# A change to a kernel

A Trainium2 kernel in raw Bass. Each change is traced through the code before it is run; then its result is given, and at the end why.

## The inputs

From the reference program:

~~~python
D_MODEL = 2048
BATCH = 1
SEQ = 256
DEPTH = 2
HEAD_DIM = 128
N_HEADS = 8
N_KV_HEADS = 2
IDX_HEADS = 16
IDX_DIM = 64
MAX_TOPK = 256
Q_BLOCK = 128
CONV_CH = 512
CONV_WIDTH = 31
MEM_LEN = 256
MEM_HEADS = 4
FFN_DIM = 4 * D_MODEL
ROPE_THETA = 500000.0
ROT_FRACTION = 4
N_BRANCH = 3
EPS = 1e-6
ATTN_DIM = N_HEADS * HEAD_DIM
KV_DIM = N_KV_HEADS * HEAD_DIM
MEM_DIM = MEM_HEADS * HEAD_DIM
SPLITS = (ATTN_DIM, KV_DIM, KV_DIM, IDX_HEADS * IDX_DIM, IDX_DIM, IDX_HEADS,
          2 * CONV_CH, MEM_DIM, N_BRANCH * D_MODEL)
N_IN = sum(SPLITS)
kernel_name = "hybrid_dsa_conformer_memory_gated_block"
_drawn_inputs = setup_inputs
def setup_inputs(seed: int = 0) -> dict:
    key = jax.random.key(seed)
    ks = jax.random.split(key, 32)
    def nrm(k, shape, fan_in, extra=1.0):
        return jax.random.normal(k, shape, jnp.float32) * (fan_in ** -0.5) * extra
    def gain(k, shape):
        return 1.0 + 0.1 * jax.random.normal(k, shape, jnp.float32)
    def bias(k, shape):
        return 0.02 * jax.random.normal(k, shape, jnp.float32)
    res_scale = (2 * DEPTH) ** -0.5
    x = jax.random.normal(ks[0], (BATCH, SEQ, D_MODEL), jnp.float32)
    mem = jax.random.normal(ks[1], (BATCH, MEM_LEN, D_MODEL), jnp.float32)
    offsets = jax.random.randint(ks[2], (BATCH, 1), 0, 1024, dtype=jnp.int32)
    positions = offsets + jnp.arange(SEQ, dtype=jnp.int32)[None, :]
    return {
        "x": x,
        "mem": mem,
        "positions": positions,
        "norm1_g": gain(ks[3], (DEPTH, D_MODEL)),
        "w_in": nrm(ks[4], (DEPTH, D_MODEL, N_IN), D_MODEL),
        "q_norm_g": gain(ks[5], (DEPTH, HEAD_DIM)),
        "k_norm_g": gain(ks[6], (DEPTH, HEAD_DIM)),
        "mem_norm_g": gain(ks[7], (DEPTH, D_MODEL)),
        "w_mem_kv": nrm(ks[8], (DEPTH, D_MODEL, 2 * MEM_DIM), D_MODEL),
        "mq_norm_g": gain(ks[9], (DEPTH, HEAD_DIM)),
        "mk_norm_g": gain(ks[10], (DEPTH, HEAD_DIM)),
        "conv_in_b": bias(ks[11], (DEPTH, 2 * CONV_CH)),
        "conv_w": nrm(ks[12], (DEPTH, CONV_WIDTH, CONV_CH), CONV_WIDTH),
        "conv_b": bias(ks[13], (DEPTH, CONV_CH)),
        "conv_ln_g": gain(ks[14], (DEPTH, CONV_CH)),
        "conv_ln_b": bias(ks[15], (DEPTH, CONV_CH)),
        "gate_b": bias(ks[16], (DEPTH, N_BRANCH * D_MODEL)),
        "w_attn_o": nrm(ks[17], (DEPTH, ATTN_DIM, D_MODEL), ATTN_DIM),
        "w_mem_o": nrm(ks[18], (DEPTH, MEM_DIM, D_MODEL), MEM_DIM),
        "w_conv_o": nrm(ks[19], (DEPTH, CONV_CH, D_MODEL), CONV_CH),
        "conv_o_b": bias(ks[20], (DEPTH, D_MODEL)),
        "w_out": nrm(ks[21], (DEPTH, D_MODEL, D_MODEL), D_MODEL, res_scale),
        "norm2_g": gain(ks[22], (DEPTH, D_MODEL)),
        "w_up": nrm(ks[23], (DEPTH, D_MODEL, FFN_DIM), D_MODEL),
        "w_down": nrm(ks[24], (DEPTH, FFN_DIM, D_MODEL), FFN_DIM, res_scale),
    }
def setup_inputs(seed=0):
    import zlib
    import numpy as np
    out = dict(_drawn_inputs(seed))
    spreads = {}
    factors = {'q_norm_g': 6.547,
     'k_norm_g': 6.44,
     'mem_norm_g': 8.0,
     'mq_norm_g': 8.0,
     'mk_norm_g': 8.0,
     'conv_in_b': 8.0,
     'conv_b': 5.302,
     'conv_ln_b': 8.0,
     'gate_b': 8.0,
     'conv_o_b': 7.017}
    for name, (base, spread) in spreads.items():
        noise = np.random.default_rng([zlib.crc32(name.encode()), seed]).standard_normal(out[name].shape)
        drawn = base * np.exp(spread * noise) if base else spread * noise
        out[name] = __import__('jax').numpy.asarray(drawn.astype(out[name].dtype))
    for name, factor in factors.items():
        out[name] = (out[name] * factor).astype(out[name].dtype)
    return out
~~~

## The kernel

This version passes the check below. Parts that the changes do not touch are left out, as marked.

~~~python
from contextlib import ExitStack
import numpy as np
import concourse.bass as bass
from concourse import mybir
F32 = mybir.dt.float32
F32R = mybir.dt.float32r
I32 = mybir.dt.int32
ALU = mybir.AluOpType
ACT = mybir.ActivationFunctionType
AX_X = mybir.AxisListType.X
P = 128
LAYERS = 2
SEQ = 256
T = SEQ // P
D = 2048
KT = D // P
HEAD = 128
HEADS, KV_HEADS, MEM_HEADS = 8, 2, 4
IDX_HEADS, IDX_DIM = 16, 64
TOPK = 64
CONV = 512
TAPS = 31
FFN = 4 * D
# ... lines 24 to 30 stand in the diff
V0 = K0 + KV_HEADS * HEAD
# ... lines 32 to 37 left out
IKW = IDX_DIM + IDX_HEADS
FRONT = 11
UNITS = 8
CHUNKS = 4
# ... lines 42 to 47 stand in the diff
TWO_PI = 6.283185307179586
# ... lines 49 to 53 left out
UNSEEN = -(2.0 ** 127)
# ... lines 55 to 63 stand in the diff
INDEX_PAIR_AT = [49, 50, 51, 52, 54, 55, 56, 57]
SEEN = [slice(SEQ, SEQ + P), slice(0, SEQ)]
SEEN_KEYS = SEQ + P
CONV_IN_FILL = [21, 22]
# ... lines 68 to 79 stand in the diff
    f += [(n, "norm", CB - 1, t) for t, n in enumerate(NORM_FILL)]
# ... lines 81 to 85 left out
    f += [(n, "mq", t, 0) for t, n in enumerate(MQ_FILL)]
# ... lines 87 to 94 stand in the diff
def fills_until(name):
# ... lines 96 to 102 stand in the diff
MASK_FREE = 62
# ... lines 104 to 107 left out
FRONT_DMAS = 7
FREQ_A = [float(np.float32(THETA) ** (np.float32(-2.0 * i) / np.float32(2 * HALF_A))) for i in range(HALF_A)]
# ... lines 110 to 116 stand in the diff
           "glu_here": 1, "glu_tanh": 1, "glu_done": 1, "pad_ready": 1, "conv_tap": TAPS, "conv_added": TAPS - 1,
# ... lines 118 to 128 left out
    def now(self, name):
        return self.n[name]
    def next(self, name, by=1):
        self.n[name] += by
        self.counted.add(name)
        return self.n[name]
    def fill(self, name):
        b = self.bank
        self.bank = 1 - b
        self.next(f"tp{b}")
        self.mark[name] = (b, self.n[f"tp{b}"])
        return b
    def emptied(self, name):
        b, k = self.mark[name]
        return b, k + 1
# ... lines 144 to 147 left out
def build(nc, x, mem, positions, norm1_g, w_in, q_norm_g, k_norm_g, mem_norm_g, w_mem_kv, mq_norm_g,
# ... lines 149 to 151 left out
    with ctx:
        kb = 1024
        base = (nc.sbuf_base + 31) // 32 * 32
        ctx.enter_context(nc.sbuf_tensor("arena", [P, nc.sbuf_usable_end - base - 64], mybir.dt.uint8))
        def at(name, shape, offset, dt=F32):
            n = 4
            for s in shape[1:]:
                n *= s
            assert base + offset + n <= nc.sbuf_usable_end, name
            return nc.alloc_sbuf_tensor_at(name, shape, dt, offset=base + int(offset))
        raw = at("raw", [P, CHUNKS, 4, COL], 0)
        hi = at("hi", [P, 4, 2, COL], 32 * kb, F32R)
        lo = at("lo", [P, 4, 2, COL], 48 * kb, F32R)
# ... lines 165 to 168 left out
        B = 96 * kb
        mqT = at("mqT", [P, MEM_HEADS, SEQ], B)
        attn_pT = at("attn_pT", [P, 2, T, SEQ], B)
        q_tok = at("q_tok", [P, T, HEADS, HEAD], B + 4 * kb)
# ... lines 173 to 179 stand in the diff
        iqT = at("iqT", [P, IDX_HEADS // 2, SEQ], X + 8 * kb)
        mask = at("mask", [P, SEEN_KEYS], X)
# ... lines 182 to 185 left out
        S = 144 * kb
        W = S + 6 * kb
# ... lines 188 to 193 stand in the diff
        mq_tok = at("mq_tok", [P, T, MEM_HEADS, HEAD], W + 12 * kb)
# ... lines 195 to 204 left out
        index = at("index", [P, SEEN_KEYS], S + 28 * kb)
# ... lines 206 to 222 left out
        def keep(name, shape, dt=F32):
            tensor = at(name, shape, small[0], dt)
            n = 4
            for s in shape[1:]:
                n *= s
            small[0] += (n + 31) // 32 * 32
            assert small[0] <= S + 6 * kb
            return tensor
# ... lines 231 to 245 left out
        mem_sum = keep("mem_sum", [P, T, CB])
        mean_sq = keep("mean_sq", [P, 3, T])
        rstd = keep("rstd", [P, 3, T])
        head_sum = keep("head_sum", [P, 8])
# ... lines 250 to 258 stand in the diff
        ROWS = [(G_MK, mk_tok[:, :, :, :], MEM_HEADS), (G_MQ, mq_tok[:, :, :, :], MEM_HEADS),
                (G_KV, kv_tok[:, :, :, :], KV_HEADS),
                (G_Q0, q_tok[:, :, 0:4], 4), (G_Q1, q_tok[:, :, 4:8], 4)]
        acc = ctx.enter_context(nc.psum_tensor("acc", [P, 2, T, COL], F32))
# ... lines 263 to 269 stand in the diff
            return ctx.enter_context(nc.semaphore(name))
        landed = [sem(f"landed{c}") for c in range(CHUNKS)]
        hi_ready = sem("hi_ready")
        lo_ready = sem("lo_ready")
        unit_done = sem("unit_done")
        acc_free = [sem(f"acc_free{i}") for i in range(2)]
        tp_full = sem("tp_full")
# ... lines 277 to 279 left out
        sc_free = [sem(f"sc_free{i}") for i in range(2)]
        dve_step = sem("dve_step")
        act_step = sem("act_step")
        pool_step = sem("pool_step")
# ... lines 284 to 287 left out
# ... lines 288 to 294 stand in the diff
        parked = sem("parked")
        x_back = sem("x_back")
        out_done = sem("out_done")
        squared = sem("squared")
        mean_ready = sem("mean_ready")
        rstd_ready = sem("rstd_ready")
        scaled = sem("scaled")
# ... lines 302 to 313 left out
        conv_added = sem("conv_added")
# ... lines 315 to 324 left out
        exps = sem("exps")
        inv_ready = sem("inv_ready")
# ... lines 327 to 333 left out
# ... lines 334 to 340 stand in the diff
                 "y_tanh_ready",
                 "swish_done", "rows_here", "head_mean", "rows_ready", "logits", "exps",
# ... lines 343 to 348 stand in the diff
# ... lines 349 to 355 left out
# ... lines 356 to 361 stand in the diff
# ... lines 362 to 369 left out
        def width_of(g):
            return IKW if g == G_IKW else COL
        block = ctx.enter_context(nc.Block())
        @block.sync
        def _(sp):
            here = Place(["unit"])
            def load(c, source):
                sp.wait_ge(lo_ready, here.next("unit", 2))
                sp.sem_inc(waited, 1)
# ... lines 379 to 388 stand in the diff
                            load(c, v_in[l, c, :, :, bass.ds(GATE0 + i * D + cb * COL, COL)])
# ... lines 390 to 409 left out
        def _(pe):
# ... lines 411 to 415 left out
            def unit(u, a_hi, a_lo, kts, w, pair, first, last):
                if first:
                    pe.wait_ge(acc_free[pair], here.next(f"acc{pair}"))
                pe.wait_ge(lo_ready, here.next("unit") + 8)
                for dk, kt in enumerate(kts):
                    for t in range(T):
                        o = acc[:, pair, t, 0:w]
                        a1, a2 = a_hi[:, kt, t * P:(t + 1) * P], a_lo[:, kt, t * P:(t + 1) * P]
                        w1, w2 = hi[:, u % 4, dk, 0:w], lo[:, u % 4, dk, 0:w]
                        pe.matmul(o, a1, w1, start=first and dk == 0, stop=False)
                        pe.matmul(o, a1, w2, start=False, stop=False)
                        mm = pe.matmul(o, a2, w1, start=False, stop=last and dk == 1)
                mm.then_inc(unit_done, 1)
            def fill(name, tiles):
                b = here.fill(name)
                pe.wait_ge(tp_free[b], here.now(f"tp{b}"))
                if tiles[0].shape[0] < P:
                    pe.sem_inc(waited, 1)
                for i, tile in enumerate(tiles):
                    k, m = tile.shape
                    mm = pe.transpose(tp[0:m, b, i, 0:k], tile, ident[0:k, 0:k])
                mm.then_inc(tp_full, 1)
            def emptied(*names):
                for name in names:
                    b, value = here.emptied(name)
                    pe.wait_ge(tp_free[b], value)
# ... lines 442 to 445 left out
            def norm_fill(b, t):
                if t == 0:
                    pe.wait_ge(scaled, here.next("scaled"))
                fill(("norm", b, t), [xg[:, b % 2, t, k * P:(k + 1) * P] for k in range(4)])
            def norm_fills(m):
# ... lines 451 to 464 stand in the diff
                mm.then_inc(unit_done, 1)
            def scores(bank, j):
                h = j - MEM_HEADS
                pe.wait_ge(sc_free[bank], here.next(f"sc{bank}"))
# ... lines 469 to 499 left out
            def side(n):
                for _, what, i, j in [f for f in FILLS if f[0] == n]:
# ... lines 502 to 512 left out
# ... lines 513 to 519 stand in the diff
                    elif what == "iq":
# ... lines 521 to 548 left out
# ... lines 549 to 557 stand in the diff
# ... lines 558 to 574 left out
            def merge(first):
                for m in range(4 * UNITS):
                    if m < 24:
                        g, u = divmod(m, UNITS)
                        unit(u, hT_hi, hT_lo, (2 * u, 2 * u + 1), COL, (1, 0, 1)[g], u == 0,
                             u == UNITS - 1)
                    elif m < 26:
                        if first and m == 24:
                            emptied(("conv_row", 1, 0))
                        u = m - 24
                        unit(m % 8, cT_hi, cT_lo, (2 * u, 2 * u + 1), COL, 0, u == 0, u == 1)
                    elif m < 28:
                        if first and m == 26:
                            emptied(("o", MEM_HEADS - 1, 0))
                        u = m - 26
                        unit(m % 8, moT_hi, moT_lo, (2 * u, 2 * u + 1), COL, 1, u == 0, u == 1)
                    else:
                        u = m - 28
                        if first:
                            emptied(("o", MEM_HEADS + 2 * u + 1, 0))
                        unit(m % 8, oT_hi, oT_lo, (2 * u, 2 * u + 1), COL, 0, u == 0, u == 3)
                    if first:
                        side(FRONT * UNITS + m)
                    else:
                        merged_fill(m - 7)
# ... lines 600 to 629 left out
            for b in range(CB - 1):
                for t in range(T):
# ... lines 632 to 649 stand in the diff
                    merge(False)
# ... lines 651 to 661 left out
        def _(act):
            here = Place(NAMES)
            def alone():
                act.sem_inc(waited, 1)
            def split(u, w):
                c = u // 2
                if u % 2 == 0:
                    if u == 0:
                        here.next("group")
                    act.wait_ge(landed[c], here.now("group") * 16)
                act.wait_ge(unit_done, here.next("unit"))
                act.activation(hi[:, u % 4, :, 0:w], raw[:, c, 2 * (u % 2):2 * (u % 2) + 2, 0:w],
                               ACT.Copy).then_inc(hi_ready, 1)
# ... lines 675 to 682 left out
            def square_sum(source, sums):
                if here.now("squared"):
                    act.wait_ge(squared, here.now("squared"))
                here.next("squared")
                act.activation(sc[:, 1].rearrange("p t s -> p (t s)"), source, ACT.Square,
                               accum_out=sums).then_inc(squared, 1)
# ... lines 689 to 696 left out
            def conv_tap_product(k):
# ... lines 698 to 710 left out
                if k == TAPS - 1:
# ... lines 712 to 718 stand in the diff
# ... lines 719 to 751 left out
                    elif what == "p":
                        if i < MEM_HEADS:
                            take(name, mem_pT[:, i % 2].rearrange("p k (t s) -> p (k t) s", t=T))
                        else:
# ... lines 756 to 766 stand in the diff
                for i, g in enumerate((G_IQ0, G_IQ1)):
                    if n == IQ_TAKEN[i]:
# ... lines 769 to 785 stand in the diff
                    if j >= 2:
                        act.wait_ge(relu_used, here.next("relu_used"))
                    act.activation(relu[:, j % 2], sc_seen[:, :, 0:SEEN_KEYS], ACT.Relu).then_inc(relu_ready, 1)
# ... lines 789 to 795 left out
                if n == GLU_TANH:
                    act.wait_ge(glu_here, here.next("glu_here"))
                    act.activation(glu_g[:, :, :], glu_g[:, :, :], ACT.Tanh, scale=0.5).then_inc(glu_tanh, 1)
                for t in range(T):
                    if n - t in ROWS_TAKEN:
                        k = ROWS_TAKEN.index(n - t)
# ... lines 802 to 808 stand in the diff
                                act.wait_ge(head_mean, here.next("head_mean"))
                        act.activation(squares[:, t, 0:heads * HEAD], acc[:, PAIR[g], t, 0:heads * HEAD],
                                       ACT.Square, scale=rstd[:, kind, t:t + 1])
                        ins = act.activation(dest[:, t].rearrange("p h d -> p (h d)"), acc[:, PAIR[g], t],
                                             ACT.Copy, scale=rstd[:, kind, t:t + 1])
                        if t == T - 1:
                            ins.then_inc(rows_here, 1)
                            act.wait_ge(rows_here, here.next("rows_here"))
                            act.sem_inc(acc_free[PAIR[g]], 1)
# ... lines 818 to 844 stand in the diff
                    act.activation(y_tanh[:, :, :], y_tok[:, :, :], ACT.Tanh, scale=0.5).then_inc(y_tanh_ready, 1)
            def merged_take(t, cols):
                if t in range(T):
                    act.wait_ge(tp_full, here.next("fill"))
                    alone()
# ... lines 850 to 860 stand in the diff
                        i = GATE_TANH.index(m)
                        act.wait_ge(gate_in, here.next("gate_in"))
                        act.activation(gates[:, i], gates[:, i], ACT.Tanh, scale=0.5).then_inc(gate_tanh, 1)
            def x_squares(b):
                act.wait_ge(scaled, here.next("scaled"))
# ... lines 866 to 898 left out
            act.activation(cos[:, :, :], fold[:, :, :], ACT.Sin, scale=-1.0,
                           bias=half_pi[:, 0:1]).then_inc(act_step, 1)
# ... lines 901 to 905 left out
# ... lines 906 to 916 stand in the diff
# ... lines 917 to 923 left out
        def _(dve):
# ... lines 925 to 934 left out
            def alone():
                dve.sem_inc(waited, 1)
            def split(u, w):
                dve.wait_ge(hi_ready, here.next("unit"))
                dve.tensor_tensor(lo[:, u % 4, :, 0:w], raw[:, u // 2, 2 * (u % 2):2 * (u % 2) + 2, 0:w],
                                  hi[:, u % 4, :, 0:w].bitcast(F32), ALU.subtract).then_inc(lo_ready, 1)
# ... lines 941 to 970 left out
            def block_done(e):
                dve.wait_ge(unit_done, origin[0] + e + 5)
# ... lines 973 to 979 left out
            def select_round(r):
# ... lines 981 to 989 left out
# ... lines 990 to 1016 stand in the diff
# ... lines 1017 to 1032 left out
                    means(0, sq_sum)
# ... lines 1034 to 1042 stand in the diff
                    if j == 0:
# ... lines 1044 to 1061 left out
                    here.next("score")
# ... lines 1063 to 1075 stand in the diff
                    ins.then_inc(glu_here, 1)
                    dve.wait_ge(glu_here, here.next("glu_here"))
                    dve.sem_inc(acc_free[PAIR[G_GLUG]], 1)
# ... lines 1079 to 1090 left out
                if n - T in ROWS_TAKEN:
                    k = ROWS_TAKEN.index(n - T)
                    _, dest, heads = ROWS[k]
                    dve.wait_ge(rows_here, here.next("rows_here"))
                    if k > 0:
                        dve.wait_ge(rows_ready, here.next("rows_ready"))
# ... lines 1097 to 1112 stand in the diff
# ... lines 1113 to 1130 left out
            def attention_merge(e):
                block_done(e)
                link(dve.scalar_tensor_tensor(gates[:, 0], gates[:, 0], 1.0, acc[:, 0], ALU.add, ALU.mult))
                dve.sem_inc(acc_free[0], 1)
                dve.tensor_tensor(merged[:, :, :], merged[:, :, :], gates[:, 0], ALU.add).then_inc(merged_ready, 1)
            def merged_low(t, cols):
                if t in range(T):
# ... lines 1138 to 1148 stand in the diff
                            attention_merge(-1)
# ... lines 1150 to 1233 left out
            for l in range(LAYERS):
# ... lines 1235 to 1252 stand in the diff
                    merged_low(m - 7, slice(KT - 4, KT))
                    if m == 4:
                        attention_merge(-1)
                    if m in X_BLOCK_DONE:
                        b = X_BLOCK_DONE.index(m)
                        if b == 0:
                            dve.wait_ge(x_back, here.next("x_back", 16))
                        add_block(b, (1, 0)[b % 2], 8 * b + 7)
                    x_side(m)
                for qu in range(FFN // D):
                    origin[0] = here.now("unit")
                    mlp(qu == 0, qu == FFN // D - 1 and l < LAYERS - 1)
                here.next("rstd_ready", 2)
                here.layer_done()
            origin[0] = here.now("unit")
            add_block(CB - 1, 0, -1)
        @block.gpsimd
        def _(pool):
            here = Place(NAMES)
            def link(ins):
                ins.then_inc(pool_step, 1)
                pool.wait_ge(pool_step, here.next("pool_step"))
                alone()
            def alone():
                pool.sem_inc(waited, 1)
# ... lines 1278 to 1289 left out
            def root(kind):
                pool.wait_ge(mean_ready, here.next("mean_ready"))
# ... lines 1292 to 1307 stand in the diff
                    alone()
                    link(pool.tensor_scalar(iw[:, :, :], ikw_tok[:, :, IDX_DIM:IKW], IDX_SCALE, None, ALU.mult))
# ... lines 1310 to 1319 stand in the diff
                    pool.wait_ge(acc_free[pair], here.now(f"acc{pair}") + 3)
                    alone()
                    rotate(iq_tok[:, :, 8 * i:8 * i + 8], HALF_I, HALF_A).then_inc(iq_turned, 1)
                if n - T in ROWS_TAKEN:
                    k = ROWS_TAKEN.index(n - T)
                    _, dest, heads = ROWS[k]
# ... lines 1326 to 1391 left out
            for l in range(LAYERS):
                pool.dma_start(tap_rows[0:TAPS, :], conv_w[l]).then_inc(front_in, 16)
                pool.dma_start(tap_rows[TAPS:TAPS + 1, :], conv_b[l].unsqueeze(0)).then_inc(front_in, 16)
                pool.dma_start(glu_b[:, :, :], rows(v_glu_b[l])).then_inc(front_in, 16)
                for i, g in enumerate((q_norm_g, k_norm_g, mq_norm_g, mk_norm_g)):
                    pool.dma_start(head_gain[:, i], rows(g[l])).then_inc(front_in, 16)
                pool.wait_ge(squared, here.now("squared") + T * CB)
# ... lines 1399 to 1404 stand in the diff
# ... lines 1405 to 1449 left out
~~~

## The check

Each version is built for the chip and then run in the instruction-level simulator with its race detector on. The run must end, and the outputs must be finite and agree with the reference within bounds. A version can fail by a data race, a semaphore race, a deadlock, NaN or inf, wrong values, a read of memory that it has not written, or a refusal by the build. The simulator fills memory that was never written with NaN and refuses most reads of bytes that still belong to an earlier tile.

## Change 1, to the kernel above

~~~diff
--- before.py
+++ after.py
@@ -24,7 +24,6 @@
 EPS = 1e-6
 COL = 512
 CB = D // COL
-SCALE = float(HEAD) ** -0.5
 IDX_SCALE = float(IDX_DIM) ** -0.5 * float(IDX_HEADS) ** -0.5
 Q0 = 0
 K0 = Q0 + HEADS * HEAD
@@ -42,6 +41,14 @@
 (G_GLUA, G_GLUG, G_IQ0, G_IKW, G_IQ1, G_MK, G_MV, G_MQ, G_KV, G_Q0, G_Q1) = range(FRONT)
 PAIR = {g: 1 - i % 2 for i, g in enumerate(
     (G_GLUA, G_GLUG, G_IQ0, G_IQ1, G_MK, G_MV, G_MQ, G_KV, G_Q0, G_Q1))}
+FRONT_CHUNKS = []
+for g in range(FRONT):
+    if g == G_IQ0:
+        FRONT_CHUNKS += [(h, c) for c in range(CHUNKS) for h in (G_IQ0, G_IKW)]
+    elif g != G_IKW:
+        FRONT_CHUNKS += [(g, c) for c in range(CHUNKS)]
+FRONT_UNITS = [(g, 2 * c + i) for g, c in FRONT_CHUNKS for i in range(2)]
+LAST = {g: n for n, (g, u) in enumerate(FRONT_UNITS) if u == UNITS - 1}
 GROUPS = FRONT + 4 * CB + CB + 2 * FFN // COL
 HALF_A, HALF_I = HEAD // 4 // 2, IDX_DIM // 4 // 2
 THETA = 500000.0
@@ -55,9 +62,9 @@
 TAKEN = -1.5 * 2.0 ** 127
 BIG = 1e30
 NORM_FILL = [2, 3]
-MEM_FILL = [[17, 18, 19, 20], [36, 37, 38, 39]]
+MEM_FILL = [[17, 18, 19, 20], [13, 14, 15, 16]]
+MEM_ORDER = [1, 0]
 TAPS_FILL = 6
-MEM_LOAD = 8
 IKW_FILL = [36, 37]
 IK_FILL = 44
 IQ_FILL = [[41, 42], [48, 49]]
@@ -68,12 +75,12 @@
 MK_FILL = [57, 58]
 MQ_FILL = [73, 74]
 K_FILL = [81, 82]
-Q_FILL = [[90, 91], [96, 98]]
+Q_FILL = [[87, 88], [95, 97]]
 CONV_OUT_FILL = [93, 95]
 CONV_ROW_FILL = [108, 109]
-HEAD_AT = [79, 81, 83, 85, 92, 94, 96, 98, 101, 103, 105, 107]
+HEAD_AT = [77, 80, 83, 86, 91, 93, 95, 97, 99, 101, 103, 105]
 TOPK_AT = 62
-TAP_AT = [27, 29] + [33 + 2 * k for k in range(TAPS - 2)]
+TAP_AT = [27 + 2 * k for k in range(TAPS)]
 def front_fills():
     f = [(TAPS_FILL, "taps", 0, 0), (IK_FILL, "ik", 0, 0)]
     f += [(n, "ikw", t, 0) for t, n in enumerate(IKW_FILL)]
@@ -87,8 +94,8 @@
     f += [(Q_FILL[h][t], "q", h, t) for h in range(2) for t in range(T)]
     f += [(n, "conv_out", t, 0) for t, n in enumerate(CONV_OUT_FILL)]
     f += [(n, "conv_row", t, 0) for t, n in enumerate(CONV_ROW_FILL)]
-    f += [(b + 6, "p", j, 0) for j, b in enumerate(HEAD_AT)]
-    f += [(b + (9 if j < MEM_HEADS else 8), "o", j, 0) for j, b in enumerate(HEAD_AT)]
+    f += [(b + 7, "p", j, 0) for j, b in enumerate(HEAD_AT)]
+    f += [(b + 10, "o", j, 0) for j, b in enumerate(HEAD_AT)]
     return sorted(f)
 FILLS = front_fills()
 EMPTY_AFTER = 4
@@ -96,7 +103,7 @@
     return [f[1:] for f in FILLS].index(name) + 1
 IKW_TAKEN, IQ_TAKEN = 35, [33, 43]
 X_SQUARES, X_MEAN = 5, 6
-MEM_SQUARES, MEM_SCALED, MEM_MEAN = [16, 33], [17, 34], 35
+MEM_SQUARES, MEM_SCALED, MEM_MEAN = [9, 10], [10, 11], 12
 GLU_A_TAKEN, GLU_G_TAKEN, GLU_TANH = 12, 19, 20
 ROWS_TAKEN = [52, 68, 76, 83, 91]
 MV_TAKEN = 60
@@ -110,7 +117,7 @@
 FREQ_I = [float(np.float32(THETA) ** (np.float32(-2.0 * i) / np.float32(2 * HALF_I))) for i in range(HALF_I)]
 A_LAYER = {"group": GROUPS, "unit": GROUPS * UNITS, "acc0": 35, "acc1": 35, "fill": 112, "tp0": 56, "tp1": 56,
            "tp_hi": 78, "score": 20, "sc0": 15, "sc1": 14, "squared": 24, "x_new": 20,
-           "dve_step": 84, "pool_step": 47, "gain_in": 48, "mem_in": 32, "front_in": 16 * FRONT_DMAS,
+           "dve_step": 84, "pool_step": 47, "gain_in": 48, "mem_in0": 16, "mem_in1": 16, "front_in": 16 * FRONT_DMAS,
            "ln_in": 32, "bias_in": 32 * CB, "parked": 32, "x_back": 16, "mean_ready": 3, "rstd_ready": 3,
            "scaled": 10, "ik_here": 2, "ikwT_here": 1, "ik_turned": 1, "iq_turned": 2,
            "relu_ready": IDX_HEADS // 2, "relu_used": IDX_HEADS // 2, "causal_done": 2, "chosen": 1,
@@ -173,7 +180,7 @@
         qT = at("qT", [P, HEADS, SEQ], B + 12 * kb)
         kv_tok = at("kv_tok", [P, T, 2 * KV_HEADS, HEAD], B + 20 * kb)
         kT = at("kT", [P, KV_HEADS, SEQ], B + 24 * kb)
-        s_buf = at("s_buf", [P, 3, T, SEQ], B + 26 * kb)
+        s_buf = at("s_buf", [P, 3 * T * SEQ], B + 26 * kb)
         X = 128 * kb
         x_tok = at("x_tok", [P, T, D], X)
         iq_tok = at("iq_tok", [P, T, IDX_HEADS, IDX_DIM], X)
@@ -188,6 +195,7 @@
         xg = at("xg", [P, 2, T, COL], W)
         wide = at("wide", [P, D], W)
         gain = at("gain", [P, D], W + 8 * kb)
+        wide_2 = at("wide_2", [P, D], S + 22 * kb)
         mk_tok = at("mk_tok", [P, T, MEM_HEADS, HEAD], W)
         mkT = at("mkT", [P, MEM_HEADS, SEQ], W + 4 * kb)
         mv_tok = at("mv_tok", [P, T, MEM_HEADS, HEAD], W + 8 * kb)
@@ -250,9 +258,9 @@
         head_rstd = keep("head_rstd", [P, 8])
         iw = keep("iw", [P, T, IDX_HEADS])
         top8 = keep("top8", [P, T, 8])
-        neg_max = keep("neg_max", [P, 3, T])
-        p_sum = keep("p_sum", [P, 3, T])
-        p_inv = keep("p_inv", [P, 3, T])
+        neg_max = keep("neg_max", [P, 4, T])
+        p_sum = keep("p_sum", [P, 4, T])
+        p_inv = keep("p_inv", [P, 4, T])
         bn = keep("bn", [P, T, 6])
         mean_var = keep("mean_var", [P, T, 2])
         ln_rstd = keep("ln_rstd", [P, T])
@@ -263,7 +271,6 @@
         tp = ctx.enter_context(nc.psum_tensor("tp", [P, 2, 4, P], F32))
         sc = ctx.enter_context(nc.psum_tensor("sc", [P, 2, T, SEQ], F32))
         sc_seen = sc[:, :, :, :].rearrange("p a t s -> p a (t s)")
-        s_seen = s_buf[:, :, :, :].rearrange("p r t s -> p r (t s)")
         p_seen = attn_pT[:, :, :, :].rearrange("p a k s -> p a (k s)")
         x_park = nc.dram_tensor("x_park", (T, P, D), F32, kind="Internal").ap()
         def sem(name):
@@ -288,7 +295,7 @@
         pos_in = sem("pos_in")
         ikwT_here = sem("ikwT_here")
         gain_in = sem("gain_in")
-        mem_in = sem("mem_in")
+        mem_in = [sem(f"mem_in{t}") for t in range(T)]
         front_in = sem("front_in")
         ln_in = sem("ln_in")
         bias_in = sem("bias_in")
@@ -334,7 +341,7 @@
         hid_ready = sem("hid_ready")
         NAMES = ["group", "unit", "acc0", "acc1", "fill", "tp0", "tp1", "tp_hi", "score", "sc0", "sc1",
                  "dve_step", "act_step", "pool_step",
-                 "gain_in", "mem_in", "front_in", "ln_in", "bias_in", "parked", "x_back", "squared",
+                 "gain_in", "mem_in0", "mem_in1", "front_in", "ln_in", "bias_in", "parked", "x_back", "squared",
                  "mean_ready", "rstd_ready", "scaled", "ik_here", "ik_turned", "iq_turned",
                  "relu_ready", "relu_used", "causal_done", "chosen", "glu_here", "glu_tanh", "glu_done",
                  "pad_ready", "conv_tap", "conv_added", "ln_stat", "ln_root", "ln_done", "ln_scaled",
@@ -343,6 +350,7 @@
                  "inv_ready", "probs", "gate_in", "gate_tanh", "bias_used", "merged_ready",
                  "x_new", "ikwT_here", "hid_relu", "hid_ready"]
         chunked = {"p": P, "k": 4}
+        mem_rows = [wide, wide_2]
         v_in = w_in.rearrange("l (c k p) n -> l c p k n", **chunked)
         v_mem = w_mem_kv.rearrange("l (c k p) n -> l c p k n", **chunked)
         v_ao = w_attn_o.rearrange("l (c k p) n -> l c p k n", **chunked)
@@ -356,6 +364,13 @@
         x_rows = x.rearrange("b (t p) d -> p (b t) d", p=P)
         mem_tokens = mem.rearrange("b (t p) d -> (b t) p d", p=P)
         out_tokens = out.rearrange("b (t p) d -> (b t) p d", p=P)
+        def head_rows(j):
+            h = j - MEM_HEADS
+            if h < 0:
+                return s_buf[:, T * SEQ * (j % 3):T * SEQ * (j % 3 + 1)]
+            return s_buf[:, SEEN_KEYS * ((h + 2) % 4):SEEN_KEYS * ((h + 2) % 4 + 1)]
+        def head_row(j, t):
+            return head_rows(j)[:, slice(t * SEQ, (t + 1) * SEQ) if j < MEM_HEADS else SEEN[t]]
         def rows(row, parts=P):
             return row.partition_broadcast(parts)
         def over(ap, axis, n):
@@ -379,10 +394,9 @@
                 sp.dma_start(raw[:, c, :, 0:source.shape[-1]], source).then_inc(landed[c], 16)
             sp.wait_ge(x_in[1], 16)
             for l in range(LAYERS):
-                for g in range(FRONT):
+                for q, (g, c) in enumerate(FRONT_CHUNKS):
                     view, c0, w = FRONT_SRC[g]
-                    for c in range(CHUNKS):
-                        load(c, view[l, c, :, :, c0:c0 + w])
+                    load(q % CHUNKS, view[l, c, :, :, c0:c0 + w])
                 for cb in range(CB):
                     for i in range(3):
                         for c in range(CHUNKS):
@@ -451,14 +465,14 @@
                 for b, n in enumerate(X_BLOCK_DONE):
                     if m - n + 2 in range(T):
                         norm_fill(b, m - n + 2)
-            def ikw_unit(u, first, last):
+            def ikw_unit(s, u, first, last):
                 if first:
                     pe.wait_ge(sc_free[0], here.next("sc0"))
                 pe.wait_ge(lo_ready, here.next("unit") + 8)
                 for dk in range(2):
                     kt = 2 * u + dk
                     o = sc[0:IKW, 0, 0, :]
-                    w1, w2 = hi[:, u % 4, dk, 0:IKW], lo[:, u % 4, dk, 0:IKW]
+                    w1, w2 = hi[:, s % 4, dk, 0:IKW], lo[:, s % 4, dk, 0:IKW]
                     pe.matmul(o, w1, hT_hi[:, kt], start=first and dk == 0, stop=False)
                     pe.matmul(o, w2, hT_hi[:, kt], start=False, stop=False)
                     mm = pe.matmul(o, w1, hT_lo[:, kt], start=False, stop=last and dk == 1)
@@ -513,7 +527,7 @@
                     elif what == "mem":
                         if j == 0:
                             pe.wait_ge(scaled, here.next("scaled"))
-                        fill(name, [wide[:, k * P:(k + 1) * P] for k in range(4 * j, 4 * j + 4)])
+                        fill(name, [mem_rows[i][:, k * P:(k + 1) * P] for k in range(4 * j, 4 * j + 4)])
                     elif what == "ik":
                         pe.wait_ge(ik_turned, here.next("ik_turned"))
                         fill(name, [ik_twice[:, t].rearrange("p a d -> p (a d)") for t in range(T)])
@@ -549,9 +563,9 @@
                     elif what == "p":
                         pe.wait_ge(probs, here.next("probs"))
                         if i < MEM_HEADS:
-                            tiles = [s_buf[:, i % 3, t, k * P:(k + 1) * P] for k in range(T) for t in range(T)]
+                            tiles = [head_row(i, t)[:, k * P:(k + 1) * P] for k in range(T) for t in range(T)]
                         else:
-                            tiles = [s_seen[:, i % 3, k * P:(k + 1) * P] for k in (1, 2, 0)]
+                            tiles = [head_rows(i)[:, k * P:(k + 1) * P] for k in (1, 2, 0)]
                         fill(name, tiles)
                     elif what == "o":
                         head_output(i)
@@ -632,18 +646,18 @@
                     norm_fill(b, t)
             for l in range(LAYERS):
                 for n in range(FRONT * UNITS):
-                    g, u = divmod(n, UNITS)
+                    g, u = FRONT_UNITS[n]
                     if n == 0:
                         emptied_before(2)
                     if n == 6:
                         emptied(("norm", CB - 1, 0), ("norm", CB - 1, 1))
                     if g == G_MK and u % 2 == 0:
-                        emptied(("mem", 1, u // 2))
+                        emptied(("mem", 1, u // 2), ("mem", 0, u // 2))
                     a = (bT_hi, bT_lo) if g in (G_MK, G_MV) else (hT_hi, hT_lo)
                     if g == G_IKW:
-                        ikw_unit(u, u == 0, u == UNITS - 1)
+                        ikw_unit(n, u, u == 0, u == UNITS - 1)
                     else:
-                        unit(u, *a, (2 * u, 2 * u + 1), COL, PAIR[g], u == 0, u == UNITS - 1)
+                        unit(n, *a, (2 * u, 2 * u + 1), COL, PAIR[g], u == 0, u == UNITS - 1)
                     side(n)
                 merge(True)
                 for c in range(1, CB):
@@ -712,7 +726,7 @@
                     here.next("conv_added", 2)
             def block_done(e):
                 act.wait_ge(unit_done, origin[0] + e + 5)
-            def side(n):
+            def side(n, l):
                 for _, what, i, j in [f for f in FILLS if f[0] + EMPTY_AFTER == n]:
                     name = (what, i, j)
                     cols = slice(i * P, (i + 1) * P)
@@ -756,11 +770,13 @@
                             take(name, p_seen[:, i % 2, 0:SEEN_KEYS].rearrange("p (b s) -> p b s", s=P), n=3)
                     elif what == "o":
                         o = moT_hi[:, i] if i < MEM_HEADS else oT_hi[:, i - MEM_HEADS]
+                        if i == 0:
+                            act.wait_ge(conv_added, here.now("conv_added"))
                         take_high(name, o.rearrange("p (t s) -> p t s", t=T), n=2)
                 if n == X_SQUARES:
                     x_squares(CB - 1)
                 if n == IKW_TAKEN:
-                    block_done(G_IKW * UNITS + 7)
+                    block_done(LAST[G_IKW])
                     act.activation(ikwT[:, :], sc[0:IKW, 0, 0, :], ACT.Copy).then_inc(ikwT_here, 1)
                     act.wait_ge(ikwT_here, here.next("ikwT_here"))
                     act.sem_inc(sc_free[0], 1)
@@ -769,17 +785,18 @@
                         if i == 0:
                             act.wait_ge(parked, here.next("parked", 32))
                             act.wait_ge(rstd_ready, here.next("rstd_ready"))
-                        block_done(g * UNITS + 7)
+                        block_done(LAST[g])
                         for t in range(T):
                             ins = act.activation(iq_tok[:, t, 8 * i:8 * i + 8, :].rearrange("p h d -> p (h d)"),
                                                  acc[:, PAIR[g], t], ACT.Copy, scale=rstd[:, 0, t:t + 1])
                         ins.then_inc(acc_free[PAIR[g]], 1)
                 if n in MEM_SQUARES:
-                    act.wait_ge(mem_in, here.next("mem_in", 16))
-                    t = MEM_SQUARES.index(n)
+                    t = MEM_ORDER[MEM_SQUARES.index(n)]
                     here.next("scaled")
-                    for b in range(CB):
-                        square_sum(wide[:, b * COL:(b + 1) * COL], mem_sum[:, t, b:b + 1])
+                    if l == 0:
+                        act.wait_ge(mem_in[t], here.next(f"mem_in{t}", 16))
+                        for b in range(CB):
+                            square_sum(mem_rows[t][:, b * COL:(b + 1) * COL], mem_sum[:, t, b:b + 1])
                 if n - EMPTY_AFTER in INDEX_PAIR_AT:
                     j = INDEX_PAIR_AT.index(n - EMPTY_AFTER)
                     act.wait_ge(sc_full, here.next("score"))
@@ -802,7 +819,7 @@
                         g, dest, heads = ROWS[k]
                         kind = 1 if g == G_MK else 0
                         if t == 0:
-                            block_done(g * UNITS + 7)
+                            block_done(LAST[g])
                             if k == 0:
                                 act.wait_ge(rstd_ready, here.next("rstd_ready"))
                             else:
@@ -818,27 +835,27 @@
                             if k == len(ROWS) - 1:
                                 here.next("head_mean")
                 if n == MV_TAKEN:
-                    block_done(G_MV * UNITS + 7)
+                    block_done(LAST[G_MV])
                     for t in range(T):
                         ins = act.activation(mv_tok[:, t].rearrange("p h d -> p (h d)"), acc[:, PAIR[G_MV], t],
                                              ACT.Copy, scale=rstd[:, 1, t:t + 1])
                     ins.then_inc(acc_free[PAIR[G_MV]], 1)
                 if n - 5 in HEAD_AT:
                     j = HEAD_AT.index(n - 5)
-                    r = j % 3
                     act.wait_ge(logits, here.next("logits"))
                     for t in range(T):
-                        row = s_buf[:, r, t] if j < MEM_HEADS else s_seen[:, r, SEEN[t]]
-                        e = act.activation(row, row, ACT.Exp, bias=neg_max[:, r, t:t + 1],
-                                           accum_out=p_sum[:, r, t:t + 1])
+                        e = act.activation(head_row(j, t), sc[:, j % 2, t] if j < MEM_HEADS else head_row(j, t), ACT.Exp,
+                                           bias=neg_max[:, j % 4, t:t + 1], accum_out=p_sum[:, j % 4, t:t + 1])
                     e.then_inc(exps, 1)
-                if n - 6 in HEAD_AT:
-                    j = HEAD_AT.index(n - 6)
-                    r = j % 3
+                    here.next("exps")
+                    if j < MEM_HEADS:
+                        act.wait_ge(exps, here.now("exps"))
+                        act.sem_inc(sc_free[j % 2], 1)
+                if n - 7 in HEAD_AT:
+                    j = HEAD_AT.index(n - 7)
                     act.wait_ge(inv_ready, here.next("inv_ready"))
                     for t in range(T):
-                        row = s_buf[:, r, t] if j < MEM_HEADS else s_seen[:, r, SEEN[t]]
-                        e = act.activation(row, row, ACT.Copy, scale=p_inv[:, r, t:t + 1])
+                        e = act.activation(head_row(j, t), head_row(j, t), ACT.Copy, scale=p_inv[:, j % 4, t:t + 1])
                     e.then_inc(probs, 1)
                 if n == Y_TANH:
                     act.wait_ge(ln_scaled, here.next("ln_scaled"))
@@ -850,11 +867,11 @@
                     b = here.fill(("merged", t))
                     act.activation(bT_hi[:, cols, t * P:(t + 1) * P], tp[:, b], ACT.Copy,
                                    scale=0.5).then_inc(tp_hi, 1)
-            def merge(first, c):
+            def merge(first, c, l):
                 for m in range(4 * UNITS):
                     split(m % UNITS, COL)
                     if first:
-                        side(FRONT * UNITS + m)
+                        side(FRONT * UNITS + m, l)
                     else:
                         merged_take(m - 11, bass.ds((c - 1) * 4, 4))
                     if m in GATE_TANH:
@@ -906,11 +923,11 @@
             for l in range(LAYERS):
                 origin[0] = here.now("unit")
                 for n in range(FRONT * UNITS):
-                    split(n % UNITS, width_of(n // UNITS))
-                    side(n)
-                merge(True, 0)
+                    split(n % UNITS, width_of(FRONT_UNITS[n][0]))
+                    side(n, l)
+                merge(True, 0, l)
                 for c in range(1, CB):
-                    merge(False, c)
+                    merge(False, c, l)
                 for m in range(CB * UNITS):
                     split(m % UNITS, COL)
                     merged_take(m - 7, slice(KT - 4, KT))
@@ -990,27 +1007,22 @@
                 settle()
                 alone()
             def head(j):
-                r = j % 3
                 dve.wait_ge(sc_full, here.next("score"))
-                if j >= 3:
-                    dve.wait_ge(tp_full, layer_fill[0] + fills_until(("p", j - 3, 0)))
+                here.next(f"sc{j % 2}")
                 if j < MEM_HEADS:
-                    ins = dve.tensor_scalar(s_buf[:, r], sc[:, j % 2], SCALE, None, ALU.mult)
+                    ins = dve.tensor_reduce(neg_max[:, j % 4], sc[:, j % 2], AX_X, ALU.max, negate=True)
                 else:
                     if j == MEM_HEADS:
                         dve.wait_ge(causal_done, here.next("causal_done"))
-                    ins = dve.scalar_tensor_tensor(s_seen[:, r, 0:SEEN_KEYS], sc_seen[:, j % 2, 0:SEEN_KEYS], SCALE,
-                                                   mask[:, :], ALU.mult, ALU.add)
-                ins.then_inc(sc_free[j % 2], 1)
-                here.next(f"sc{j % 2}")
-                dve.wait_ge(sc_free[j % 2], here.now(f"sc{j % 2}") + 1)
-                if j < MEM_HEADS:
-                    ins = dve.tensor_reduce(neg_max[:, r], s_buf[:, r], AX_X, ALU.max, negate=True)
-                else:
+                    before = (2, 2, 3, 3)[j - MEM_HEADS] if j < MEM_HEADS + 4 else j - 4
+                    dve.wait_ge(tp_full, layer_fill[0] + fills_until(("p", before, 0)))
+                    dve.tensor_tensor(head_rows(j), sc_seen[:, j % 2, 0:SEEN_KEYS], mask[:, :], ALU.add
+                                      ).then_inc(sc_free[j % 2], 1)
+                    dve.wait_ge(sc_free[j % 2], here.now(f"sc{j % 2}") + 1)
                     for t in range(T):
-                        ins = dve.tensor_reduce(neg_max[:, r, t:t + 1], s_seen[:, r, SEEN[t]], AX_X, ALU.max, negate=True)
+                        ins = dve.tensor_reduce(neg_max[:, j % 4, t:t + 1], head_row(j, t), AX_X, ALU.max, negate=True)
                 ins.then_inc(logits, 1)
-            def side(n):
+            def side(n, l):
                 for _, what, i, j in [f for f in FILLS if f[0] + EMPTY_AFTER == n]:
                     name = (what, i, j)
                     if what == "norm":
@@ -1034,9 +1046,12 @@
                 if n in MEM_SCALED:
                     if n == MEM_SCALED[0]:
                         dve.wait_ge(gain_in, here.next("gain_in", 16))
-                    dve.wait_ge(squared, here.now("squared") + CB * (MEM_SCALED.index(n) + 1))
-                    dve.tensor_tensor(wide[:, :], wide[:, :], gain[:, :], ALU.mult).then_inc(scaled, 1)
-                if n == MEM_MEAN:
+                    t = MEM_ORDER[MEM_SCALED.index(n)]
+                    dve.wait_ge(mem_in[t], here.next(f"mem_in{t}", 16))
+                    if l == 0:
+                        dve.wait_ge(squared, here.now("squared") + CB * (MEM_SCALED.index(n) + 1))
+                    dve.tensor_tensor(mem_rows[t][:, :], mem_rows[t][:, :], gain[:, :], ALU.mult).then_inc(scaled, 1)
+                if n == MEM_MEAN and l == 0:
                     means(1, mem_sum)
                 if n - EMPTY_AFTER in INDEX_PAIR_AT:
                     j = INDEX_PAIR_AT.index(n - EMPTY_AFTER)
@@ -1063,13 +1078,13 @@
                 if n == GLU_A_TAKEN:
                     dve.wait_ge(front_in, here.next("front_in", 16 * FRONT_DMAS))
                     dve.wait_ge(rstd_ready, here.next("rstd_ready"))
-                    block_done(G_GLUA * UNITS + 7)
+                    block_done(LAST[G_GLUA])
                     for t in range(T):
                         ins = dve.scalar_tensor_tensor(glu_a[:, t], acc[:, PAIR[G_GLUA], t], rstd[:, 0, t:t + 1],
                                                        glu_b[:, 0], ALU.mult, ALU.add)
                     ins.then_inc(acc_free[PAIR[G_GLUA]], 1)
                 if n == GLU_G_TAKEN:
-                    block_done(G_GLUG * UNITS + 7)
+                    block_done(LAST[G_GLUG])
                     for t in range(T):
                         ins = dve.scalar_tensor_tensor(glu_g[:, t], acc[:, PAIR[G_GLUG], t], rstd[:, 0, t:t + 1],
                                                        glu_b[:, 1], ALU.mult, ALU.add)
@@ -1097,16 +1112,17 @@
                     link(dve.tensor_reduce(head_sum[:, 0:T * heads].rearrange("p (t h) -> p t h", t=T),
                                            squares[:, :, 0:heads * HEAD].rearrange("p t (h d) -> p t h d", d=HEAD),
                                            AX_X, ALU.add))
-                    dve.tensor_scalar(head_sum[:, 0:T * heads], head_sum[:, 0:T * heads], 1.0 / HEAD, EPS,
+                    one, eps = (1.0, HEAD * EPS) if ROWS[k][0] in (G_MQ, G_Q0, G_Q1) else (1.0 / HEAD, EPS)
+                    dve.tensor_scalar(head_sum[:, 0:T * heads], head_sum[:, 0:T * heads], one, eps,
                                       ALU.mult, ALU.add).then_inc(head_mean, 1)
                     if k == len(ROWS) - 1:
                         here.next("rows_ready")
                 if n - 4 in HEAD_AT:
                     head(HEAD_AT.index(n - 4))
                 if n - 6 in HEAD_AT:
-                    r = HEAD_AT.index(n - 6) % 3
+                    j = HEAD_AT.index(n - 6)
                     dve.wait_ge(exps, here.next("exps"))
-                    dve.reciprocal(p_inv[:, r], p_sum[:, r]).then_inc(inv_ready, 1)
+                    dve.reciprocal(p_inv[:, j % 4], p_sum[:, j % 4]).then_inc(inv_ready, 1)
                 if n == LN_STATS:
                     b, value = here.emptied(("conv_out", 1, 0))
                     dve.wait_ge(tp_free[b], value)
@@ -1138,11 +1154,11 @@
                     c = slice(t * P, (t + 1) * P)
                     here.next("fill")
                     take_low(("merged", t), bT_lo[:, cols, c], bT_hi[:, cols, c], scale=0.5)
-            def merge(first, c):
+            def merge(first, c, l):
                 for m in range(4 * UNITS):
                     split(m % UNITS, COL)
                     if first:
-                        side(FRONT * UNITS + m)
+                        side(FRONT * UNITS + m, l)
                     else:
                         merged_low(m - 11, bass.ds((c - 1) * 4, 4))
                         if m == 4:
@@ -1235,18 +1251,18 @@
                 layer_fill[0] = here.now("fill")
                 origin[0] = here.now("unit")
                 for n in range(FRONT * UNITS):
-                    split(n % UNITS, width_of(n // UNITS))
+                    split(n % UNITS, width_of(FRONT_UNITS[n][0]))
                     if n == 0 and l == 0:
                         scale_block(CB - 1)
                     if n == 3 and l > 0:
                         add_block(CB - 1, 0, -1)
                         scale_block(CB - 1)
-                    side(n)
-                merge(True, 0)
+                    side(n, l)
+                merge(True, 0, l)
                 alone()
                 for c in range(1, CB):
                     origin[0] = here.now("unit")
-                    merge(False, c)
+                    merge(False, c, l)
                 origin[0] = here.now("unit")
                 for m in range(CB * UNITS):
                     split(m % UNITS, COL)
@@ -1292,16 +1308,7 @@
                 pool.tensor_tensor(rstd[:, kind], mean_sq[:, kind], minus_half[:, 0:T],
                                    ALU.pow).then_inc(rstd_ready, 1)
             def side(n, l):
-                if n == MEM_LOAD + EMPTY_AFTER:
-                    pool.wait_ge(unit_done, here.now("unit") + 5 + MEM_LOAD)
-                    alone()
-                    pool.wait_ge(scaled, here.next("scaled"))
-                    alone()
-                    pool.dma_start(gain[:, :], rows(mem_norm_g[l])).then_inc(gain_in, 16)
-                    pool.wait_ge(tp_full, here.now("fill") + fills_until(("norm", CB - 1, T - 1)))
-                    alone()
-                    pool.dma_start(wide[:, :], mem_tokens[0]).then_inc(mem_in, 16)
-                if n == MEM_MEAN + 1:
+                if n == MEM_MEAN + 1 and l == 0:
                     root(1)
                 if n == IKW_FILL[-1] + EMPTY_AFTER:
                     pool.wait_ge(ik_here, here.next("ik_here", T))
@@ -1310,10 +1317,6 @@
                     link(rotate(ikw_tok[:, :, 0:IDX_DIM].unsqueeze(2), HALF_I, HALF_A))
                     pool.tensor_copy(ik_twice[:, :, :, :], over(ikw_tok[:, :, 0:IDX_DIM], 2, 2)
                                      ).then_inc(ik_turned, 1)
-                if n == MEM_FILL[0][-1] + 1:
-                    pool.wait_ge(tp_full, here.now("fill") + fills_until(("mem", 0, KT // 4 - 1)))
-                    alone()
-                    pool.dma_start(wide[:, :], mem_tokens[1]).then_inc(mem_in, 16)
                 if n in IQ_TAKEN:
                     i = IQ_TAKEN.index(n)
                     pair = PAIR[(G_IQ0, G_IQ1)[i]]
@@ -1399,6 +1402,13 @@
                 alone()
                 for t in range(T):
                     pool.dma_start(x_park[t], x_tok[:, t]).then_inc(parked, 16)
+                pool.dma_start(wide_2[:, :], mem_tokens[1]).then_inc(mem_in[1], 16)
+                pool.wait_ge(scaled, here.next("scaled"))
+                alone()
+                pool.dma_start(gain[:, :], rows(mem_norm_g[l])).then_inc(gain_in, 16)
+                pool.wait_ge(tp_full, here.now("fill") + fills_until(("norm", CB - 1, T - 1)))
+                alone()
+                pool.dma_start(wide[:, :], mem_tokens[0]).then_inc(mem_in[0], 16)
                 pool.memset(uT[:, :, 0:TAPS - 1], 0.0).then_inc(pad_ready, 1)
                 root(0)
                 for n in range(FRONT * UNITS):
~~~

### Trace

1. The hunks in order.
   - `SCALE` goes. `FRONT_CHUNKS`, `FRONT_UNITS` and `LAST` interleave G_IQ0 and G_IKW by chunk.
   - The `MEM_FILL`, `Q_FILL`, `HEAD_AT`, `TAP_AT`, `MEM_SQUARES`, `MEM_SCALED` and `MEM_MEAN` timings move; `MEM_ORDER` is new.
   - The counter `mem_in` splits into `mem_in0` and `mem_in1`, for two semaphores.
   - `s_buf` becomes flat, and `wide_2` is added at S+22 KiB. `neg_max`, `p_sum` and `p_inv` go from 3 to 4 slots.
   - `head_rows` and `head_row` address `s_buf`.
   - The sync queue loads by `FRONT_CHUNKS`. PE `ikw_unit` takes a slot `s`. The memory fills read `mem_rows[i]`.
   - ACT: `side` gets `l`; there is a `conv_added` wait; memory squares run only for `l == 0`; Exp reads PSUM `sc` for memory heads and frees `sc_free`; the probability scale moves to n-7.
   - DVE: `head` is rewritten, memory scaling waits on `mem_in[t]`, `means(1, ...)` runs only for `l == 0`, and the query epsilon is changed.
   - Pool: `root(1)` runs only for `l == 0`; the memory and gain DMAs move to the head of the layer.

2. Unit order. G_IQ0 is group 2, so its block starts at n=16. The pattern is IQ0 units 0,1, IKW 0,1, IQ0 2,3, and so on up to n=31. `LAST[G_IQ0]` is 29, `LAST[G_IKW]` is 31, and IQ1 occupies 32 to 39. Does the ring slot agree? Chunk q goes to `raw` chunk q%4. `split(n % UNITS, ...)` uses `raw[:, u//2]` and `hi[:, u%4]`, so n=18 gives raw chunk 1 and slot 2. The sync queue's ninth pair, q=9 (IKW chunk 0), lands in 9%4=1. PE uses `hi[:, n % 4]`, which is 2. Widths come from `FRONT_UNITS[n][0]`. This agrees at n=31 too: chunk 15%4=3, slot 3.

3. Does a take wait for a unit not yet allowed to run? At n=33 ACT needs `unit_done` at origin+34, which covers unit 29. Its own splits already run through 33. At n=35 it needs origin+36 for unit 31, which is likewise split. No cycle arises.

4. Score buffer reuse. `s_buf` has 1536 words. Memory head j uses 512*(j%3), and self head h uses 384*((h+2)%4).
   - h=0 takes 768..1152, over memory rows 1 and 2. `before` is 2, so p fills through head 2 are complete.
   - h=1 takes 1152..1536, over row 2, with before=2.
   - h=2 takes 0..384, over row 0, whose last user is head 3, with before=3.
   - h=3 takes 384..768, over rows 0 and 1, with before=3.
   - From h=4 on, j-4 is the previous owner of the same slot.
   
   Memory head 3 writes row 0 at n=86+5=91. ACT took p fill 0 at 77+7+4=88, behind a `tp_full` completion. The reuse is covered.

5. Memory-head PSUM. DVE reduces `sc[:, j % 2]` into `neg_max` and posts `logits`. ACT waits for `logits`, reads `sc` in Exp, waits on `exps` itself and only then increments `sc_free`. PE waits on `sc_free` before refilling. DVE's read therefore completes before ACT's read, and the two engines are not in the bank together.

6. Query scaling. With `one=1.0` and `eps=HEAD*EPS`, the reciprocal root of (sum + 128*EPS) equals the old rstd times 128**-0.5. That factor replaces `SCALE` for MQ, Q0 and Q1, while keys keep 1/HEAD. The mathematics is equivalent.

7. Memory rows. `wide_2` spans S+22 to S+30 KiB. `gain` ends at W+16 = S+22 KiB, and `index` starts at S+28 KiB but is used from about n=49, after the fills at 13 to 16. Other tenants of that range lie in left-out lines, so nothing is claimed about them. In layer 0 Pool issues both row DMAs and the gain DMA before its loop. ACT waits for `mem_in[t]` before squaring, and DVE waits for `mem_in[t]`, `gain_in` and `squared` before multiplying in place. The first fill at n=13 waits for `scaled`, posted at DVE's n=10. The order holds.

8. Now the layer-gated statistics. `mem` is the same in both layers, and `rstd[:, 1]` sits in a kept tensor, so recomputing it is numerically unnecessary. Which semaphore counts went away with it? `root(kind)` ends with `ALU.pow).then_inc(rstd_ready, 1)`. After the change the call is `if n == MEM_MEAN + 1 and l == 0: root(1)`. `A_LAYER` still lists `"mean_ready": 3, "rstd_ready": 3`.

9. Consumers of `rstd_ready` on ACT: at the first IQ take (n=33), `act.wait_ge(rstd_ready, here.next("rstd_ready"))`. At ROWS_TAKEN[0]=52, with t=0 and k=0, `if k == 0: act.wait_ge(rstd_ready, here.next("rstd_ready"))`. The second line has no test on `l`, although `side(n, l)` now receives it. Both run in both layers.

10. Layer 0 by hand: `root(0)` makes it 1 and `root(1)`, at n=13, makes it 2. ACT waits for 1 at n=33 and 2 at n=52. The later norm's root makes it 3, matching the three slots of `rstd` and the per-layer count of 3. Layer 0 passes.

11. Layer 1 by hand, from base 3: `root(0)` makes it 4. At n=33 ACT waits for 4, which is met. At n=13 Pool skips `root(1)`, so the count stays 4. At n=52 ACT waits for 5. Is there another increment before that? The only remaining one is the root of the norm after the mixing block, whose means need this layer's output. That output needs ACT to split units 53 onward, and ACT is stopped at 52. PE then stops on `sc_free`, DVE in `split` on `hi_ready`, and the sync queue on `lo_ready`. The Trainium skill's page on debugging hangs gives an unsatisfiable set of semaphore waits as a usual cause of a hang.

12. Could the base absorb the missing step? The body of `layer_done` is left out. Whatever base it sets, ACT asks for two steps within layer 1 by n=52, while Pool gives one. Layer 0 really produced three, and DVE's own `here.next("rstd_ready", 2)` plus its GLU wait also total three. DVE's `mean_ready` follows the same gate as its Pool consumer, so that pair stays in step; `rstd_ready` on ACT does not.

13. Weighing: the slot order, score rows, PSUM handover and scaling close. The range under `wide_2` is not fully visible and remains only a possible race. The `rstd_ready` shortfall in layer 1 is certain on every schedule. The forecast is that the run stops in layer 1 at ACT's n=52 with all engines waiting.

Verdict before the run: it deadlocks (chance of passing: 6 in 100).

### Result

The version deadlocked.

~~~text
DeadlockException: Deadlock detected!
simulate(): machine quiescent with 12 timeline(s) still parked — deadlock:
  Core 0: DVE waits for ACT, ACT waits for PL, PL waits for DVE.
  Core 0: DVE is stuck at I-22287 (TensorTensor, kernel.py:956): hi_ready (Sem104) is 557 and must be >= 558. ACT I-18539 (Activation, kernel.py:687) would add 1, but comes 2 instructions after I-18536, where ACT is stuck; 450 more instructions would add to it.
  Core 0: ACT is stuck at I-18536 (Activation, kernel.py:827): rstd_ready (Sem142) is 4 and must be >= 5. PL I-24397 (TensorTensor, kernel.py:1308) would add 1, but comes 91 instructions after I-24257, where PL is stuck.
  Core 0: PL is stuck at I-24257 (TensorTensor, kernel.py:1333): head_mean (Sem164) is 5 and must be >= 6. DVE I-22315 (TensorScalarPtr, kernel.py:1116) would add 1, but comes 16 instru
~~~

## Trying a fix

Steps 9 and 11 found this fault: ACT I-18536 is stuck with `rstd_ready` at 4 and 5 wanted, for want of the skipped `root(1)`. The repair must drop ACT's extra step in layer 1 only, nested under `k == 0`, so that the `else` wait on `head_mean` keeps its count.

~~~diff
--- before.py
+++ after.py
@@ -822,5 +822,6 @@
                             block_done(LAST[g])
                             if k == 0:
-                                act.wait_ge(rstd_ready, here.next("rstd_ready"))
+                                if l == 0:
+                                    act.wait_ge(rstd_ready, here.next("rstd_ready"))
                             else:
                                 act.wait_ge(head_mean, here.next("head_mean"))
~~~

In layer 1 ACT now takes only the step to 4 before the second norm, so its next step is 5, which the last root supplies. `rstd[:, 1]` is unchanged since layer 0, where ACT already waited for it. Layer 0 keeps its three steps. The risk is a left-out line that uses a fixed layer count of `squared`, `mean_ready` or `rstd_ready` late in layer 1. ACT's printed `rstd_ready` counts step by event, so a pass is likely. Chance of passing: 83 in 100.

The patched version passed the check.

The run confirms that the patched version passes; it was not run on a chip. The patch cures the fault and gives up nothing: ACT no longer waits for a root that layer 1 does not run. ACT's third step, which the forecast counts, rests on left-out lines. DVE's `here.next("rstd_ready", 2)` still counts two later roots in layer 1, where one runs. The pass shows that this count does no harm here, but it is worth mending.

## Why change 1 failed

Where a root is gated by layer and no other increment takes its place, each wait that counts it must leave it out of its target in the layers where it does not run. The rule comes from the counts: before the change `root(1)` ran in both layers, so the three increments of `"rstd_ready": 3` always covered ACT's unconditional step at `k == 0`.

On a chip the run would hang too: the Trainium skill's page on debugging hangs names unsatisfiable semaphore waits as a cause.

The trace in hindsight. The forecast was right, and steps 9 to 11 decided it. One false step: step 2 says "The sync queue's ninth pair, q=9", but q counts from 0, so q=9 is the tenth; the slot 9%4=1 still holds. Step 11 lists where ACT, PE, DVE and the sync queue stop and leaves out Pool's own stop at `head_mean`. Step 7's "used from about n=49" for `index` rests on left-out lines, as does step 12's `mean_ready` remark, since the body of `means` is left out. The possible overlap under `wide_2` stands in the patched version too, which the simulator accepted.

To carry over. When a change makes a producer of a counted semaphore run in only some layers, check every engine's waits and count advances on that semaphore for the layers where it no longer runs.
